# A transformer block with mixer, attention and mixture-of-experts stages

A Trainium2 kernel in Tile, and a series of changes to it. Each change is traced through the code, then its result is given.

Weight units are loaded by `nc.sync.dma_start` into the 18-slot `units` pool, most of them split into a high and a low part (`hi`, `lo`) by ScalarE and VectorE, and multiplied on TensorE into eight PSUM banks. Only the SP queue is scheduled by hand; the other engines' work is ordered by data dependencies, slot releases and the extra `issue_after` edges. Each step of `take` or `take_unit` runs the functions that `post` has made due and then advances the generators in `bg`, so evacuations and side work are traced between matmul groups. In the expert loop `gather` builds inputs in `xs`, `gate_up`, `hidden` and `down` process them, `put_weights` fills `wsel[g]` for four pairs of experts, and `put_back` adds the weighted results to `x`. A `tc.If` handles tokens left over, and the last `put_back` and the final normalisation follow it.

## The inputs

The reference program's inputs, by name, type and shape:

~~~text
x: float32 [1, 256, 1024]
p: float32 [1, 1, 256, 256]
g_mix_pre: float32 [1, 1024]
w_in: float32 [1, 1024, 8192]
w_sgu_s: float32 [1, 8, 128, 128]
b_sgu_s: float32 [1, 8, 128]
g_sgu_v: float32 [1, 1024]
b_sgu_v: float32 [1, 1024]
w_sgu_out: float32 [1, 1024, 1024]
w_dw: float32 [1, 31, 1, 1024]
b_dw: float32 [1, 1024]
g_conv_ln: float32 [1, 1024]
b_conv_ln: float32 [1, 1024]
w_conv_out: float32 [1, 1024, 1024]
w_pool: float32 [1, 4, 256, 256]
s_pool: float32 [1, 1024]
w_pool_out: float32 [1, 1024, 1024]
w_out: float32 [1, 1024, 1024]
g_mix_post: float32 [1, 1024]
g_ffn_pre: float32 [1, 1024]
w_ffn_in: float32 [1, 1024, 5632]
w_ffn_out: float32 [1, 2816, 1024]
g_ffn_post: float32 [1, 1024]
w_ple: float32 [1, 256, 1024]
w_ple_gate: float32 [1, 1024, 1024]
c_2: float32 [1, 1024]
w_ada_2: float32 [1, 1024, 6144]
b_ada_2: float32 [1, 6144]
g_mix_2: float32 [1, 1024]
w_in_2: float32 [1, 1024, 3072]
g_dil_out_2: float32 [1, 512]
g_sb_out_2: float32 [1, 512]
w_out_2: float32 [1, 1024, 1024]
g_ffn_2: float32 [1, 1024]
w_group_2: float32 [1, 1024, 4]
w_expert_2: float32 [1, 1024, 32]
w_gate_2: float32 [1, 32, 1024, 512]
w_up_2: float32 [1, 32, 1024, 512]
w_down_2: float32 [1, 32, 512, 1024]
g_final_2: float32 [1024]
~~~

## The kernel

This version passes the check below. Parts that the changes do not touch are left out, as marked.

~~~python
import math
from contextlib import ExitStack, contextmanager, nullcontext
import numpy as np
import concourse.bass as bass
import concourse.tile as tile
from concourse import mybir
from concourse._compat import with_exitstack
F32 = mybir.dt.float32
F32R = mybir.dt.float32r
BF16 = mybir.dt.bfloat16
AF = mybir.ActivationFunctionType
OP = mybir.AluOpType
AX = mybir.AxisListType
PSUM = bass.MemoryType.PSUM
EPS = 1e-6
NE = 32
NCOL = 128 + 128 + 64 + 32 + 256 + 64 + 32
NATT = 384 + 128 + 2
def _plan():
    seq = []
    seq += [("pz", g) for g in (3, 2)]
    seq += [("conv", j) for j in range(8)]
# ... lines 23 to 64 left out
ROW = [MOE0 + 6 * s[1] + {"eg": 0, "eu": 2, "ed": 4}[s[0]] + s[2] if i >= MOE0 else i
       for i, s in enumerate(PLAN)]
def _cols(w, c0, n):
    k = w.shape[0] // 128
    return w[:, c0 * 128:(c0 + n) * 128].reshape(k, 128, n, 128).transpose(1, 2, 0, 3)
# ... lines 70 to 114 left out
def _vec(v):
    return np.asarray(v).reshape(-1, 128).T
VECS = ["g_mix_pre", "g_mix_post", "g_ffn_pre", "g_ffn_post", "b_dw", "g_conv_ln", "b_conv_ln",
        "s_pool", "g_sgu_v", "b_sgu_v", "g_mix_2", "g_dil_out_2", "g_sb_out_2", "g_ffn_2", "g_final_2", "b_ada_2"]
VOFF = {}
# ... lines 120 to 123 left out
NVEC = _o
NPAR = NVEC + 8 * 31
def _shape_constants():
# ... lines 127 to 144 left out
    first = np.broadcast_to(np.tile(8 * (32 * np.arange(32, dtype=f) + 1), 2)[None], (128, 64))
# ... lines 146 to 149 left out
def _layout(a):
    a = {k: np.asarray(v) for k, v in a.items()}
    ws = np.empty((len(PLAN), 128, 2048), np.float32)
    for i, s in enumerate(PLAN):
        ws[ROW[i]] = _unit(a, s).reshape(128, 2048)
    par = np.concatenate([_vec(a[n]) for n in VECS]
                         + [a["w_dw"][0, :, 0, :].T.reshape(8, 128, 31).transpose(1, 0, 2).reshape(128, 248)], 1)
    cst, att, cnt = _shape_constants()
    c = np.ascontiguousarray
    return {
        "ws": ws,
        "par": c(par),
        "cst": cst,
# ... lines 163 to 172 left out
def bc(ap, shape):
    return ap.to_broadcast(shape)
NS = 18
NH = 8
ASIDE = (2, 5)
@with_exitstack
def block_kernel(ctx: ExitStack, tc: tile.TileContext, A, out):
    nc = tc.nc
    P = 128
    V, S, G, T = nc.vector, nc.scalar, nc.gpsimd, nc.tensor
    last = {}
    def act(out, in_, func, **k):
        ins = S.activation(out, in_, func, **k).ins
        last["act" if func in (AF.Copy, AF.Identity, AF.Square, AF.Abs) else "func"] = ins
        return ins
    def table(func):
        with tc.issue_after(last["func"]):
            S.preload_act_table(func)
    @contextmanager
    def later(ins):
        with tc.issue_after(ins) if ins is not None else nullcontext():
            yield
    def mm(*a, **k):
        last["mm"] = T.matmul(*a, **k).ins
    consts = ctx.enter_context(tc.tile_pool(name="consts", bufs=1))
    units = ctx.enter_context(tc.tile_pool(name="units", bufs=NS))
    tmp = ctx.enter_context(tc.tile_pool(name="tmp", bufs=2))
    first = ctx.enter_context(ExitStack())
    halves = first.enter_context(tc.tile_pool(name="halves", bufs=NH))
    tpool = [first.enter_context(tc.tile_pool(name="wide", bufs=8))]
    psum = ctx.enter_context(tc.tile_pool(name="psum", bufs=8, space=PSUM))
    ctx.enter_context(tc.manual_schedule(engines={mybir.EngineType.SP}))
    live = [0]
    def unit(name, dt=F32):
        live[0] += 1
        assert live[0] <= NS, (name, live)
        return units.tile([P, 2048], dt, name=name, tag="u")
    def free(n=1):
        live[0] -= n
    def ps(name="ps"):
        return psum.tile([P, 512], F32, name=name, tag="ps")
    def t512(name, dt=F32):
        return tpool[0].tile([P, 512], dt, name=name, tag="t")
    def t256(name, dt=F32, shape=(P, 256)):
        return tmp.tile(list(shape), dt, name=name, tag="r", bufs=4)
    def k8(t):
        return t.rearrange("p (k t) -> p k t", k=8)
    def k2v(t):
        return t.rearrange("p (k t) -> p k t", k=2)
    def flat(ap):
        return ap.rearrange("p k t -> p (k t)")
    def over2(r):
        return bc(r[:, None, :], [P, 2, 256])
    st = {"order": 3, "hold": [], "dma": 0, "conv": 0, "use": 0, "cap": 4, "ahead": 2}
    raw, split = {}, {}
    NU = len(PLAN)
    def is_ada(h):
        return h < 2 * NU and PLAN[h // 2][0] == "ada"
    def whole(u):
        m = u - MOE0
        return m < NU - MOE0 - 4 and m % 16 == 9
    def prefetch(upto=-1):
        while st["dma"] < NU and ((len(raw) < st["cap"] and live[0] < NS) or st["dma"] <= upto):
            u = st["dma"]
            raw[u] = unit("raw")
            n = 2 if u == 0 else 1
            for i in range(n):
                c = slice(i * 2048 // n, (i + 1) * 2048 // n)
                nc.sync.dma_start(raw[u][:, c], A["ws"][ROW[u]][:, c])
            st["dma"] += 1
    cond = {}
    def convert():
        h = st["conv"]
        u, i = divmod(h, 2)
        prefetch(u)
        r = raw[u][:, i * 1024:(i + 1) * 1024]
        if is_ada(h):
            col = 2 * PLAN[u][1] + i
            V.scalar_tensor_tensor(r, r, 1.0, cond["c"], op0=OP.mult, op1=OP.mult,
                                   accum_out=mod[:, col:col + 1])
        else:
            lo = halves.tile([P, 1024], F32R, name="lo", tag="h")
            hi = halves.tile([P, 1024], F32R, name="hi", tag="h")
            after = st["hold"].pop(0) if st["hold"] else (None, None)
            with later(after[0]):
                act(hi, r, AF.Copy)
            with later(after[1]):
                st["lo"] = V.tensor_sub(lo, r, hi).ins
            split[h] = (hi, lo)
        if i:
            raw.pop(u)
            free()
        st["conv"] += 1
    def convert_unit(parts=1):
        u = st["mconv"]
        prefetch(u)
        if whole(u):
            split[u] = (raw[u],)
        else:
            hi, lo = unit("hi", F32R), unit("lo", F32R)
            for i in range(parts):
                c = slice(i * 2048 // parts, (i + 1) * 2048 // parts)
                after = st["hold"].pop(0) if st["hold"] else (None, None)
                with later(after[0]):
                    st["hi"] = act(hi[:, c], raw[u][:, c], AF.Copy)
                with later(after[1]):
                    st["lo"] = V.tensor_sub(lo[:, c], raw[u][:, c], hi[:, c]).ins
            split[u] = (hi, lo)
            raw.pop(u)
            free()
        st["mconv"] += 1
    def take_unit(*name):
        u = st["use"]
        assert PLAN[u] == tuple(name), (PLAN[u], name)
        st["use"] = u + 1
        prefetch()
        while st["mconv"] <= min(u + 2, NU - 1):
            convert_unit()
        prefetch()
        for i in range(2):
            st["step"] += 1
            settle()
            pull(st["bg"])
            if not i:
                yield split.pop(u)
        if whole(u):
            raw.pop(u)
            free()
        else:
            free(2)
    def take(*name):
        u = st["use"]
        while PLAN[u][0] == "ada":
            u += 1
        assert PLAN[u] == tuple(name), (PLAN[u], name)
        st["use"] = u + 1
        for h in (2 * u, 2 * u + 1):
            n, k = h, st["ahead"]
            while k and n < 2 * NU - 1:
                n += 1
                k -= not is_ada(n)
            prefetch()
            while st["conv"] <= min(n, 2 * MOE0 - 1):
                convert()
            prefetch()
            st["step"] += 1
            settle()
            pull(st["bg"])
            yield split.pop(h)
    due = []
    st["step"] = 0
    def post(fn, n=1):
        due.append((st["step"] + n, fn))
    def settle(all_=False):
        while due and (all_ or min(d[0] for d in due) <= st["step"]):
            i = min(range(len(due)), key=lambda i: due[i][0])
            fn = due.pop(i)[1]
            with behind():
                fn()
    @contextmanager
    def behind():
        on = st["order"] == 1
        with later(st["hi"] if on else None), later(st["lo"] if on else None):
            yield
    def flush():
        settle(True)
    bg, bg2 = [], []
    st["bg"] = 1
    def pull_from(q, n):
        while q and n > 0:
            try:
                next(q[0])
                n -= 1
            except StopIteration:
                q.pop(0)
    def pull(n=1):
        with later(st["lo"] if st["order"] & 1 else None), later(last["mm"] if st["order"] & 2 else None), behind():
            pull_from(bg, n)
            pull_from(bg2, 1)
    def drain():
        while bg or bg2:
            pull(1000)
    x = k8(unit("x"))
    par = consts.tile([P, NPAR], F32, name="par")
    nc.scalar.dma_start(par, A["par"])
    for k in range(0, 8, 2):
        nc.sync.dma_start(x[:, k:k + 2], A["xt"][:, k:k + 2])
    prefetch()
    cst = consts.tile([P, NCOL], F32, name="cst")
    nc.sync.dma_start(cst, A["cst"])
    wr = consts.tile([P, 8, 36], F32, name="wr")
    nc.sync.dma_start(wr, A["wr"])
    mod = consts.tile([P, 48], F32, name="mod")
    aux1, aux2 = unit("aux1"), unit("aux2")
    swT = aux1[:, :1024].rearrange("p (h i) -> p h i", h=8)
    cnt = aux1[:, 1024:]
    rowb = aux2[:, 1024:]
    def everywhere(dst, src):
        nc.scalar.dma_start(dst, bass.AP(tensor=src.tensor, offset=src.offset, ap=[[0, P], [1, 1024]]))
    nc.sync.dma_start(cnt, A["cnt"])
    def vec(name, k=None):
        o = VOFF[name]
        return par[:, o:o + 8] if k is None else par[:, o + k:o + k + 1]
# ... lines 376 to 382 left out
    ones = consts.tile([P, P], F32, name="ones")
    V.memset(ones, 1.0 / 1024)
    epst = consts.tile([P, 1], F32, name="epst")
    V.memset(epst, EPS)
    one1 = consts.tile([P, P], F32, name="one1")
    V.memset(one1, 1.0)
    def split_act(src, hi, lo):
        act(hi, src, AF.Copy)
        V.tensor_sub(lo, src, hi)
    def square_sum(acc, src, first, last, wait=0, added=1):
        sq = t512("sq")
        st["sq"] = act(sq, src, AF.Square)
# ... lines 395 to 402 left out
        def add():
            for i in range(2):
                mm(acc[:, :256], ones, sq[:, i * 256:(i + 1) * 256], start=j == added - 1 and i == 0,
                   stop=last and i == 1)
        if wait:
            post(add, wait)
        else:
            add()
    def rstd_of(acc, mult=1.0):
        r = t256("rstd")
        act(r, acc[:, :256], AF.Sqrt, bias=epst, scale=mult)
        V.reciprocal(r, r)
        return r
    def fm(dst, w, t0, xh, xl, ks, start=True, stop=True):
        hi, lo = w
        n = len(ks)
        for i, k in enumerate(ks):
            c = slice((t0 + i) * 128, (t0 + i + 1) * 128)
            mm(dst, hi[:, c], xh[:, k], start=start and i == 0, stop=False)
            mm(dst, hi[:, c], xl[:, k], start=False, stop=False)
            mm(dst, lo[:, c], xh[:, k], start=False, stop=stop and i == n - 1)
    K8 = list(range(8))
    def fm2(name, xh, xl, *unit_name):
        p = ps(name)
        for m, w in enumerate(take(*unit_name)):
            fm(p[:, m * 256:(m + 1) * 256], w, 0, xh, xl, K8)
        return p
    def fmk(name, xh, xl, names):
        banks = [ps(name) for _ in names]
        ws = [list(take(*u)) for u in names]
        for k in K8:
            for p, w in zip(banks, ws):
                for m, (hi, lo) in enumerate(w):
                    d = p[:, m * 256:(m + 1) * 256]
                    c = slice(k * 128, (k + 1) * 128)
                    mm(d, hi[:, c], xh[:, k], start=k == 0 and m == 0, stop=False, skip_group_check=True)
                    mm(d, lo[:, c], xh[:, k], start=False, stop=False, skip_group_check=True)
                    mm(d, hi[:, c], xl[:, k], start=False, stop=k == 7, skip_group_check=True)
        return banks
    def tm(dst, xh, xl, k0, start, stop, *unit_name):
        for m, (hi, lo) in enumerate(take(*unit_name)):
            for i in range(2):
                k = k0 + 2 * m + i
                c = slice(i * 512, (i + 1) * 512)
                a, z = start and k == k0, stop and k == k0 + 3
                for tt in range(2):
                    t = slice(tt * 128, (tt + 1) * 128)
                    mm(dst[tt], xh[:, k, t], hi[:, c], start=a, stop=False)
                    mm(dst[tt], xl[:, k, t], hi[:, c], start=False, stop=False)
                    mm(dst[tt], xh[:, k, t], lo[:, c], start=False, stop=z)
    def normed_part(xt, gname, rstd, k2, hi, lo):
        t = t512("nt")
        for i in range(2):
            k = 2 * k2 + i
            V.scalar_tensor_tensor(t[:, i * 256:(i + 1) * 256], xt[:, k], vec(gname, k), rstd,
                                   op0=OP.mult, op1=OP.mult)
        split_act(t, flat(hi[:, 2 * k2:2 * k2 + 2]), flat(lo[:, 2 * k2:2 * k2 + 2]))
    def normed(xt, gname, rstd):
        hi, lo = k8(unit("nh", F32R)), k8(unit("nl", F32R))
        for k2 in range(4):
            normed_part(xt, gname, rstd, k2, hi, lo)
        return hi, lo
    def scaled(xt, gname, ks, hi, lo):
        for k in ks:
            act(hi[:, k], xt[:, k], AF.Copy, scale=vec(gname, k))
            V.scalar_tensor_tensor(lo[:, k], xt[:, k], vec(gname, k), hi[:, k], op0=OP.mult, op1=OP.subtract)
    acc = ps("ss")
    xgh, xgl = k8(unit("xgh", F32R)), k8(unit("xgl", F32R))
# ... lines 471 to 473 left out
    def first_rstd():
        for k2 in range(4):
            square_sum(acc, flat(x[:, 2 * k2:2 * k2 + 2]), k2 == 0, k2 == 3)
        rs.append(rstd_of(acc))
        rs.extend((k8(unit("nh", F32R)), k8(unit("nl", F32R))))
        for k2 in range(4):
            post(lambda k2=k2: normed_part(x, "g_mix_pre", rs[0], k2, *rs[1:]), k2 + 1)
    post(first_rstd, 1)
    def pool_in(g, xh, xl, r=None):
        p = fm2("pz", xh, xl, "pz", g)
        def window():
            zp = k2v(t512("zp"))
            if r is not None:
                V.tensor_tensor(zp, k2v(p), over2(r[0]), op=OP.mult)
            else:
                act(flat(zp), p, AF.Copy)
            src = zp
            for d in range(g + 1):
# ... lines 492 to 498 left out
            G.tensor_tensor(k2v(t), k2v(t), zp, op=OP.subtract)
            post(lambda: split_act(t, flat(plh[:, 2 * g:2 * g + 2]), flat(pll[:, 2 * g:2 * g + 2])), 4)
        post(window, 3 if r is not None and not r else 1)
    for g in (3, 2):
        pool_in(g, xgh, xgl, rs)
# ... lines 504 to 508 left out
    def w_dw(j, k):
        return par[:, NVEC + 31 * j + k:NVEC + 31 * j + k + 1]
    def taps_aside(j):
        act(ca[:, j], ch[:, j], AF.Identity, bias=vec("b_dw", j), scale=w_dw(j, 30))
        for d in range(1, 31):
            t = t256("tap")
            act(t[:, :256 - d], ch[:, j, :256 - d], AF.Copy, scale=w_dw(j, 30 - d))
            G.tensor_tensor(ca[:, j, d:], ca[:, j, d:], t[:, :256 - d], op=OP.add)
            if d % 2 == 0:
                yield
    def taps(j):
        def w(k):
            return w_dw(j, k)
# ... lines 522 to 527 left out
    def mean_of(acc, sums):
        for j, t in enumerate(sums):
            for i in range(2):
                mm(acc[:, :256], ones, t[:, i * 256:(i + 1) * 256], start=j + i == 0, stop=j + i == 2)
# ... lines 532 to 578 left out
        def gated(j=j, p=p):
            sg = t256("sg")
            act(sg, p[:, 256:], AF.Sigmoid)
            V.tensor_mul(ch[:, j], p[:, :256], sg)
            (bg2 if j in ASIDE else bg).append((taps_aside if j in ASIDE else taps)(j))
# ... lines 584 to 594 left out
    bn = tmp.tile([P, 2, 2, 6], F32, name="bn", tag="bn", bufs=1)
# ... lines 596 to 599 left out
        def value(n=n, pv=pv):
            for tt in range(2):
                c = slice(n * 512, (n + 1) * 512)
                act(vt[:, tt, c], pv[tt], AF.Gelu_apprx_tanh)
                V.bn_stats(bn[:, tt, n], vt[:, tt, c])
        post(value)
    ag = tmp.tile([P, 2, 2], F32, name="ag", tag="ag", bufs=1)
    mx = k8(unit("mx"))
    def value_norm():
        for tt in range(2):
            V.bn_aggr(ag[:, tt], bn[:, tt].rearrange("p a b -> p (a b)"))
        act(ag[:, :, 1:2], ag[:, :, 1:2], AF.Sqrt, bias=epst)
        V.reciprocal(ag[:, :, 1:2], ag[:, :, 1:2])
        for tt in range(2):
            V.tensor_scalar(vt[:, tt], vt[:, tt], ag[:, tt, 0:1], ag[:, tt, 1:2], op0=OP.subtract, op1=OP.mult)
# ... lines 615 to 620 left out
        def keep():
            for i in range(2):
                h = 2 * h2 + i
                V.scalar_tensor_tensor(mx[:, h].rearrange("p (n t) -> p n t", n=2),
                                       p[:, i * 256:(i + 1) * 256].rearrange("p (n t) -> p n t", n=2),
                                       vec("g_sgu_v", h), bc(rowb[:, None, h * 128:(h + 1) * 128], [P, 2, 128]),
                                       op0=OP.mult, op1=OP.add)
# ... lines 628 to 631 left out
        def keep():
            for h in range(4):
                c = slice((4 * n + h) * 128, (4 * n + h + 1) * 128)
                V.scalar_tensor_tensor(rowb[:, c], p[:, h * 128:(h + 1) * 128], vec("b_sgu_v", 4 * n + h),
                                       rowb[:, c], op0=OP.mult, op1=OP.add)
# ... lines 637 to 648 left out
            def keep(g=g, p=p):
                for m in range(2):
                    k = 2 * g + m
                    act(pmh[:, k], p[:, m * 256:(m + 1) * 256], AF.Copy, scale=vec("s_pool", k))
                    V.scalar_tensor_tensor(pml[:, k], p[:, m * 256:(m + 1) * 256], vec("s_pool", k), pmh[:, k],
                                           op0=OP.mult, op1=OP.subtract)
            post(keep)
    mg = k8(unit("mg"))
    def gate(b, j, sg):
        p = fm2("pgt", hnh, hnl, "gate", b, j)
        post(lambda: act(sg, p, AF.Sigmoid))
    def branch(b, bh, bl, first=False, last=None):
        if last:
            gates = unit("gates")
# ... lines 663 to 697 left out
        def gated(j=j, p=p):
            t = t512("uv")
            act(t, p, AF.Gelu_apprx_tanh)
            V.tensor_mul(t, t, flat(mx[:, 2 * j:2 * j + 2]))
            split_act(t, flat(uvh[:, 2 * j:2 * j + 2]), flat(uvl[:, 2 * j:2 * j + 2]))
# ... lines 703 to 722 left out
        def inorder(f, *a, **k):
            e = "act" if f is act else "dve"
            with later(before.get(e)):
                i = f(*a, **k)
                before[e] = i if f is act else i.ins
            return before[e]
# ... lines 729 to 745 left out
    for j in range(4):
        p = fm2("po", mgh, mgl, "wo", j)
        o4.append(p)
        post(lambda j=j, p=p: square_sum(acc, p, j == 0, j == 3, wait=1, added=3))
    free(2)
    pw = k8(unit("pw"))
# ... lines 752 to 765 left out
    def upper(k2, x2, inorder):
        for k in (2 * k2, 2 * k2 + 1):
            inorder(act, xh[:, k], x[:, k], AF.Copy, scale=vec("g_ffn_pre", k))
        inorder(act, flat(pw[:, 2 * k2:2 * k2 + 2]), pws[k2], AF.Copy)
        square_sum(acc2, x2, k2 == 0, k2 == 3)
    def lower(k2, inorder):
        for k in (2 * k2, 2 * k2 + 1):
            inorder(V.scalar_tensor_tensor, xl[:, k], x[:, k], vec("g_ffn_pre", k), xh[:, k],
                    op0=OP.mult, op1=OP.subtract)
# ... lines 775 to 787 left out
            def gate_f(p=p, sg=sg):
                V.tensor_tensor(k2v(sg), k2v(p), over2(r), op=OP.mult)
                act(sg, sg, AF.Silu)
            post(gate_f)
            p = fm2("pfu", xh, xl, "fu", j)
            def hidden_f(j=j, p=p, sg=sg):
                V.tensor_tensor(k2v(sg), k2v(sg), over2(r), op=OP.mult)
                V.tensor_mul(sg, p, sg)
                fh, fl = t512("fh", F32R), t512("fl", F32R)
                split_act(sg, fh, fl)
                fs[j] = (fh, fl)
# ... lines 799 to 817 left out
    def upper(k2, x2, inorder):
        last["upper"] = inorder(act, flat(xh[:, 2 * k2:2 * k2 + 2]), x2, AF.Copy)
    def lower(k2, inorder):
        c = slice(2 * k2, 2 * k2 + 2)
        ins = inorder(V.tensor_sub, flat(xl[:, c]), flat(x[:, c]), flat(xh[:, c]))
        if not k2:
            held.append((last["upper"], ins))
# ... lines 825 to 828 left out
    def ple(j, p):
        sg = t512("sg")
        act(sg, p, AF.Sigmoid)
        x2 = flat(x[:, 2 * j:2 * j + 2])
        V.tensor_mul(sg, sg, flat(pw[:, 2 * j:2 * j + 2]))
        V.tensor_add(x2, x2, sg)
        square_sum(acc, x2, j == 0, j == 3, wait=1)
# ... lines 836 to 877 left out
    gm = consts.tile([P, 2, 8], F32, name="gm")
# ... lines 879 to 894 left out
    def project(a):
        t = k8(unit("qk"))
        qk[a] = t
        for j in range(4):
            p = fm2("pq", hh, hl, "qk", a, j)
            post(lambda j=j, p=p: act(flat(t[:, 2 * j:2 * j + 2]), p, AF.Copy,
                                               scale=0.125 if j < 2 else 1.0))
    def project_v(a):
# ... lines 903 to 905 left out
        def keep():
            for tt in range(2):
                V.tensor_copy(vv[:, a, tt], pv[tt])
        post(keep)
    def head(t, h, part):
        r = slice((h % 2) * 64, (h % 2) * 64 + 64)
        return t[r, (0 if part == "q" else 4) + h // 2]
# ... lines 913 to 921 left out
    def wide(name):
        return unit(name).rearrange("p (h c) -> p h c", h=4)
# ... lines 924 to 954 left out
    B = ((0, slice(0, 128)), (1, slice(128, 384)))
    def dilated(hs):
        t = qk[0]
        mx = tmp.tile([P, 4, 2], F32, name="mx", tag="mx", bufs=2)
        den = tmp.tile([P, 4, 2], F32, name="den", tag="den", bufs=2)
# ... lines 960 to 988 left out
        for i, h in enumerate(hs):
# ... lines 990 to 992 left out
            w[h] = e[h]
            act(w[h], p[:, :384], AF.Copy)
        yield
        weighted(0, hs, w)
        free()
    def go(g):
        for _ in g:
            return
    mxh, mxl = {}, {}
    def normed_heads(a, acc):
        r = rstd_of(acc, 2.0)
        for k2 in range(2):
            t = t512("nt")
            for i in range(2):
                k = 2 * k2 + i
                V.scalar_tensor_tensor(t[:, i * 256:(i + 1) * 256], o_all[:, 4 * a + k],
                                       vec("g_sb_out_2" if a else "g_dil_out_2", k), r,
                                       op0=OP.mult, op1=OP.mult)
            h, l = t512("mxh", F32R), t512("mxl", F32R)
            split_act(t, h, l)
            mxh[2 * a + k2], mxl[2 * a + k2] = k2v(h), k2v(l)
    def head_squares(a):
        acc = ps("ss")
        for k2 in range(2):
            square_sum(acc, flat(o_all[:, 4 * a + 2 * k2:4 * a + 2 * k2 + 2]), k2 == 0, k2 == 1)
        return acc
# ... lines 1019 to 1022 left out
    go(d0)
    post(lambda: go(d0), 1)
    post(lambda: go(d1), 2)
    post(lambda: go(d1), 3)
    post(lambda: go(d0), 4)
    post(lambda: go(d1), 6)
    project(1)
    flush()
    s0, s1 = stick(A0), stick(A1)
    go(s0)
    post(lambda: go(s0), 1)
    post(lambda: go(d0), 2)
    post(lambda: go(d1), 4)
    pb = ps("pb")
    for k in range(8):
# ... lines 1038 to 1040 left out
    brow = consts.tile([P, 36], F32, name="brow")
# ... lines 1042 to 1048 left out
    for k4 in range(2):
        p = ps("pb")
        for i in range(4):
# ... lines 1052 to 1054 left out
            mm(p[:, i * 128:(i + 1) * 128], one1, t, start=True, stop=True)
        act(shift[:, k4 * 512:(k4 + 1) * 512], p, AF.Copy)
    project_v(0)
    flush()
    go(s0)
    go(s0)
    go(s1)
    go(s1)
    go(d0)
    go(d1)
    go(s1)
    go(s1)
    acc = head_squares(0)
    with tc.issue_after(last["func"]):
        normed_heads(0, acc)
    project_v(1)
    flush()
    go(s0)
    go(s1)
    normed_heads(1, head_squares(1))
    free(7)
    st["cap"] = 11
    po = [ps("po") for i in range(4)]
    for u in range(4):
        w2 = list(take("wo2", u))
        h, l = mxh[u], mxl[u]
        for m in range(8):
            d = po[m // 2][:, (m % 2) * 256:(m % 2 + 1) * 256]
            c = slice(m * 128, (m + 1) * 128)
            for k, (hi, lo) in enumerate(w2):
                mm(d, hi[:, c], h[:, k], start=(u == 0 and k == 0 and m % 2 == 0), stop=False, skip_group_check=True)
                mm(d, hi[:, c], l[:, k], start=False, stop=False, skip_group_check=True)
                mm(d, lo[:, c], h[:, k], start=False, stop=(u == 3 and k == 1), skip_group_check=True)
    first.close()
    moe = ctx.enter_context(ExitStack())
    pairs = moe.enter_context(tc.tile_pool(name="pairs", bufs=3, reuse_waits="tile"))
    tpool[0] = moe.enter_context(tc.tile_pool(name="wide2", bufs=5, reuse_waits="tile"))
    st["mconv"] = MOE0
    convert_unit(2)
    acc = ps("ss")
    plg = ps("plg")
    for j in range(4):
        for i in range(2):
            k = 2 * j + i
            V.scalar_tensor_tensor(x[:, k], po[j][:, i * 256:(i + 1) * 256], mod[:, 16 + k:17 + k], x[:, k],
                                   op0=OP.mult, op1=OP.add)
        square_sum(acc, flat(x[:, 2 * j:2 * j + 2]), j == 0, j == 3, added=4)
        for k in (2 * j, 2 * j + 1):
            mm(plg[:36, :256], wr[:, k], x[:, k], start=k == 0, stop=k == 7)
    held = [(st["sq"], st["sqadd"]), (st["sq"],)]
    std = t256("std", shape=(1, 256))
    std_ = act(std, acc[0:1, :256], AF.Sqrt, bias=epst[0:1])
    table(AF.Exp)
    lgT = t256("lgT", shape=(36, 256))
    held[1] += (V.tensor_copy(lgT, plg[:36, :256]).ins,)
    ptk = ps("ptk")
    for tt in range(2):
        t = slice(tt * 128, (tt + 1) * 128)
# ... lines 1113 to 1115 left out
        mm(ptk[:, 128 + tt:129 + tt], std[:, t], ident[:1, :1], start=False, stop=True, skip_group_check=True)
    end = last["mm"]
    hth, htl = (unit(n, F32R).rearrange("p (t n) -> p t n", t=2) for n in ("hth", "htl"))
    rt = consts.tile([P, 600], F32, name="rt")
# ... lines 1120 to 1167 left out
    last_pick = picked(1)
    ranked = last["mm"]
    rows = []
    for k4 in range(2):
        for tt in range(2):
            p = ps("pT")
            with tc.issue_after(ranked if k4 else end):
                for i in range(4):
                    mm(p[:, i * 128:(i + 1) * 128], x[:, 4 * k4 + i, tt * 128:(tt + 1) * 128], gains[:, 4 * k4 + i],
                       start=True, stop=True)
            rows.append((k4, tt, p))
    def keep_rows():
        for k4, tt, p in rows:
            c = slice(k4 * 512, (k4 + 1) * 512)
            t = t512("row")
            V.scalar_tensor_tensor(t, p, rk[:, tt:tt + 1], shift[:, c], op0=OP.mult, op1=OP.add)
            split_act(t, hth[:, tt, c], htl[:, tt, c])
# ... lines 1185 to 1193 left out
    def weights():
        V.tensor_tensor(ge, lg[:, :, 0:4], bc(gv[:, :, None], [P, 2, 4]), op=OP.subtract)
        V.tensor_tensor(ge, ge, bc(rk[:, :, None], [P, 2, 4]), op=OP.mult)
        act(ge, ge, AF.Exp)
        V.tensor_tensor(ed, top[:, 1], top[:, 0], op=OP.subtract)
        V.tensor_tensor(ed, ed, rk, op=OP.mult)
        act(ed, ed, AF.Exp)
        V.tensor_tensor(ms, at, end_slot, op=OP.is_lt)
        V.tensor_tensor(jk, pick, bc(ms[:, None], [P, 2, 2, 32]), op=OP.mult)
        V.tensor_reduce(fit, jk, axis=AX.X, op=OP.add)
        V.tensor_reduce(gs, ge, axis=AX.X, op=OP.add)
        V.reciprocal(gs, gs)
        V.tensor_scalar(wt[:, 1], ed, 1.0, None, op0=OP.add)
        V.reciprocal(wt[:, 1], wt[:, 1])
        V.tensor_tensor(wt[:, 0], gs, wt[:, 1], op=OP.mult)
        V.tensor_tensor(wt[:, 1], wt[:, 0], ed, op=OP.mult)
        for q in range(1, 4):
            slg.append(rtile(2, 2))
            V.tensor_scalar(slg[q], sl, -256.0 * q, None, op0=OP.add)
    xg, wsel = {}, {}
    xs = [pairs.tile([P, 8, 2, 192], F32R, name="xs", tag=f"xs{i}", bufs=1) for i in range(2)]
    hsz = [pairs.tile([P, 4, 192], F32R, name="hsz", tag=f"hsz{i}", bufs=1) for i in range(2)]
# ... lines 1216 to 1220 left out
    def gather(g):
        if g % 2 == 0:
            oh = ohs[g // 2] = [pairs.tile([P, 256], F32R, name="oh", tag="oh", bufs=4) for tt in range(2)]
            for tt in range(2):
                t1 = t256("oh1")
                V.tensor_scalar(t1, slot, slg[g // 2][:, 0, tt:tt + 1], None, op0=OP.is_equal)
                last["oh"] = V.scalar_tensor_tensor(oh[tt], slot, slg[g // 2][:, 1, tt:tt + 1], t1,
                                                    op0=OP.is_equal, op1=OP.add).ins
            yield
            yield
        oh = [t[:, (g % 2) * 128:(g % 2 + 1) * 128] for t in ohs[g // 2]]
        for k2 in range(4):
            p = ps("pg")
            for kk in range(2):
                k = 2 * k2 + kk
                for i, h in enumerate((hth, htl)):
                    c = slice(kk * 256 + i * 128, kk * 256 + (i + 1) * 128)
                    for tt in range(2):
                        mm(p[:, c], h[:, tt, k * 128:(k + 1) * 128], oh[tt],
                           start=kk + i + tt == 0, stop=tt == 1, skip_group_check=True)
            def keep(k2=k2, p=p):
                pv = p.rearrange("p (k i a b r) -> p k i a b r", k=2, i=2, a=2, b=2)
                for kk in range(2):
                    o = xs[g % 2][:, 2 * k2 + kk].rearrange("p a (h i r) -> p a h i r", h=3, i=2)
                    last["xg"] = act(o[:, :, 0:3:2], pv[:, kk].rearrange("p i a b r -> p a b i r"), AF.Copy)
            post(keep, 2)
            yield
    def put_weights(g):
        gw = [t512("gw") for tt in range(2)]
        for tt in range(2):
            t = [t256("gw1") for i in range(2)]
            for i in range(2):
                V.tensor_scalar(t[i], slot, slg[g][:, i, tt:tt + 1], wt[:, i, tt:tt + 1],
                                op0=OP.is_equal, op1=OP.mult)
            g4 = gw[tt].rearrange("p (e i r) -> p e i r", e=8, i=2)
            t3 = [v.rearrange("p (e r) -> p e r", e=8) for v in t]
            for i in range(2):
                V.tensor_tensor(g4[:, :, i], t3[0], t3[1], op=OP.add)
            yield
            yield
        for _ in range(6):
            yield
        wsel[g] = pairs.tile([P, 1024], F32, name="ws", tag="ws", bufs=1).rearrange("p (q t) -> p q t", q=4)
        for q2 in range(2):
            p = ps("pw")
            for i in range(2):
                for tt in range(2):
                    q = 2 * q2 + i
                    T.transpose(p[:, i * 256 + tt * 128:i * 256 + (tt + 1) * 128],
                                gw[tt][:, q * 128:(q + 1) * 128], ident)
            post(lambda p=p, q2=q2: act(wsel[g][:, 2 * q2:2 * q2 + 2].rearrange("p q t -> p (q t)"), p,
                                                 AF.Copy), 2)
            yield
    gy = {}
    def rows_times(terms):
        def run(ws):
            for j, w in enumerate(ws):
                for dst, rows, k, a, z in terms:
                    mm(dst, rows if len(ws) > 1 else rows.bitcast(F32), w[:, k * 512:(k + 1) * 512],
                       start=a and j == 0, stop=z and j == len(ws) - 1, skip_group_check=True)
        return run
    pes, gyu = {}, {}
    def window(t, e):
        return t[:, (e % 2) * 64:(e % 2) * 64 + 128]
    def gate_up(e):
        x4 = xs[e // 4 % 2][:, :, e // 2 % 2]
        q, odd = e // 2, e % 2 == 1
        if not odd:
            pes[q] = [ps("pe"), ps("pe")]
        for i, nm in enumerate(("eg", "eu")):
            p = pes[q][i]
            for k2 in range(2):
                for ws in take_unit(nm, e, k2):
                    rows_times([(p, window(x4[:, 4 * k2 + k], e), k, not odd and k2 + k == 0, odd and k2 + k == 4)
                                for k in range(4)])(ws)
        if odd:
            if q % 2 == 0:
                g = unit("gy")
                gy[q], gy[q + 1] = g[:, :1024], g[:, 1024:]
            for i in range(2):
                post(lambda i=i, p=pes[q][i]: act(gy[q][:, i * 512:(i + 1) * 512], p, AF.Copy), i + 2)
    def hidden(q):
        t = gy[q]
# ... lines 1304 to 1310 left out
        def product():
            act(sg, p[:, 0:256], AF.Silu)
            V.tensor_mul(sg, p[:, 256:512], sg)
        def parts():
            act(ho[:, :, 0:3:2, 0], sv, AF.Copy)
            V.tensor_sub(ho[:, :, 0:3:2, 1], sv, ho[:, :, 0:3:2, 0])
        post(product, 2)
# ... lines 1318 to 1320 left out
    def down(e, hs):
        odd = e % 2 == 1
        if not odd:
            pds[:] = [ps("pd"), ps("pd")]
        for k2 in range(2):
            for ws in take_unit("ed", e, k2):
                rows_times([(pds[n], window(hs[:, 2 * k2 + i], e), 2 * i + n, not odd and k2 + i == 0,
                             odd and k2 + i == 2) for i in range(2) for n in range(2)])(ws)
        if odd:
            y = gy[e // 2]
            def keep(pd=list(pds)):
                for n in range(2):
                    if n and e == NE - 1:
                        V.tensor_copy(y[:, n * 512:(n + 1) * 512], pd[n])
                    else:
                        act(y[:, n * 512:(n + 1) * 512], pd[n], AF.Copy)
            post(keep, 2)
    def put_back(qs, after=None):
        for f2 in range(4):
            p = ps("py")
            for i in range(2):
                f = 2 * f2 + i
                for n, q in enumerate(qs):
                    mm(p[:, i * 256:(i + 1) * 256], gy[q][:, f * 128:(f + 1) * 128],
                       wsel[q // 4][:, q % 4], start=n == 0, stop=n == len(qs) - 1)
            def add(f2=f2, p=p):
                for i in range(2):
                    f = 2 * f2 + i
                    V.scalar_tensor_tensor(x[:, f], p[:, i * 256:(i + 1) * 256], mod[:, 40 + f:41 + f], x[:, f],
                                           op0=OP.mult, op1=OP.add)
            if after:
                after(add)
            else:
                post(add, 3)
            yield
        for q in qs:
            gy.pop(q)
            if q % 2:
                free()
    st["hold"] = held
    st["cap"] = 6
    convert_unit(2)
    st["order"] = 1
    keep_rows()
    free()
    for _ in gather(0):
        pass
    flush()
    with tc.issue_after(last["oh"]):
        weights()
    for p in range(NE // 2 + 1):
        if p < NE // 2:
            gate_up(2 * p)
        if p:
            if p == NE // 2:
                flush()
            hs = hidden(p - 1)
            if p == NE // 2:
                flush()
        if p < NE // 2:
            gate_up(2 * p + 1)
            if p % 2 == 0 and p < NE // 2 - 2:
                bg.append(gather(p // 2 + 1))
            if p % 4 == 2:
                bg.append(put_weights(p // 4))
            if p % 2 == 1:
                drain()
        if p:
            for e in (2 * p - 2, 2 * p - 1):
                down(e, hs)
            if p % 4 == 0 and p < NE // 2:
                post(lambda p=p: bg.insert(0, put_back([p - 4, p - 3, p - 2, p - 1])), 3)
            elif p == NE // 2 - 1:
                post(lambda p=p: bg.insert(0, put_back([p - 3, p - 2, p - 1])), 3)
    flush()
    drain()
    flush()
    full = tmp.tile([P, 1], F32, name="full", tag="full", bufs=1)
    V.tensor_reduce(full, fit, axis=AX.XY, op=OP.add)
    pn = ps("pn")
    mm(pn[:1, :1], full, one1[:, 0:1], start=True, stop=True)
    left = tmp.tile([1, 1], mybir.dt.int32, name="left", tag="left", bufs=1)
    V.tensor_scalar(left, pn[:1, :1], -1.0, 512.0, op0=OP.mult, op1=OP.add)
    n_left = nc.values_load(left, min_val=0, max_val=512)
    with tc.If(n_left > 0):
        hx = k8(unit("hx"))
        for k2 in range(4):
            p = ps("pT")
            for i in range(2):
                for tt in range(2):
                    k = 2 * k2 + i
                    for h in (hth, htl):
                        mm(p[:, i * 256 + tt * 128:i * 256 + (tt + 1) * 128],
                           h[:, tt, k * 128:(k + 1) * 128].bitcast(F32), ident, start=i + tt == 0 and h is hth,
                           stop=h is htl, skip_group_check=True)
            act(flat(hx[:, 2 * k2:2 * k2 + 2]), p, AF.Copy)
        wo = tmp.tile([P, 2, 64], F32, name="wo", tag="r", bufs=4)
        V.tensor_scalar(fit, fit, -1.0, 1.0, op0=OP.mult, op1=OP.add)
        V.tensor_tensor(fit, fit, wt, op=OP.mult)
        for i in range(2):
            V.tensor_tensor(wo[:, :, 32 * i:32 * i + 32], pick[:, i], bc(fit[:, i, :, None], [P, 2, 32]), op=OP.mult)
        V.tensor_add(wo[:, :, 0:32], wo[:, :, 0:32], wo[:, :, 32:64])
        woT = tmp.tile([32, 256], F32, name="woT", tag="r", bufs=4)
        p = ps("pT")
        for tt in range(2):
            T.transpose(p[:32, tt * 128:(tt + 1) * 128], wo[:, tt, 0:32], ident)
        V.tensor_copy(woT, p[:32, :256])
        turn = tmp.tile([32, 1], F32, name="turn", tag="turn", bufs=1)
        G.iota(turn, pattern=[[0, 1]], base=0, channel_multiplier=1, allow_small_or_imprecise_dtypes=True)
        sel = tmp.tile([32, P], F32, name="sel", tag="sel", bufs=1)
        wb = tmp.tile([P, 256], F32, name="wb", tag="r", bufs=4)
        xm = k8(unit("xm"))
        with tc.For_i(0, NE, 1) as e:
            wu = [unit("wu") for i in range(6)]
            for i in range(6):
                nc.sync.dma_start(wu[i], A["ws"][bass.ds(MOE0 + 6 * e + i, 1)].rearrange("u p n -> p (u n)"))
            V.tensor_scalar(sel, bc(turn, [32, P]), 0.0, None, op0=OP.is_equal)
            V.tensor_scalar(turn, turn, -1.0, None, op0=OP.add)
# ... lines 1439 to 1444 left out
            for f2 in range(2):
                pp = []
                for i in range(2):
                    p = ps("pe")
                    for m in range(2):
                        f = 2 * f2 + m
                        for k in range(8):
                            c = (k % 4) * 512 + f * 128
                            mm(p[:, m * 256:(m + 1) * 256], wu[2 * i + k // 4][:, c:c + 128], xm[:, k],
                               start=k == 0, stop=k == 7)
                    pp.append(p)
                t = t512("hid")
                act(t, pp[0], AF.Silu)
                V.tensor_mul(t, pp[1], t)
                hid.append(t)
            for d2 in range(4):
                p = ps("pd")
# ... lines 1462 to 1476 left out
    zero = tmp.tile([P, 1], F32, name="zero", tag="full", bufs=1)
    ctx.enter_context(tc.issue_after(act(zero, x[:, 0, 0:1], AF.Sqrt, scale=0.0)))
    V.tensor_add(epst, epst, zero)
    back = []
    for _ in put_back([NE // 2 - 1], back.append):
        pass
    end = last["mm"]
    for f2, add in enumerate(back):
        add()
        with tc.issue_after(end):
            square_sum(acc, flat(x[:, 2 * f2:2 * f2 + 2]), f2 == 0, f2 == 3)
    r = rstd_of(acc)
    for k2 in range(4):
        for k in (2 * k2, 2 * k2 + 1):
            act(x[:, k], x[:, k], AF.Copy, scale=vec("g_final_2", k))
        x2 = x[:, 2 * k2:2 * k2 + 2]
        (G if k2 == 3 else V).tensor_tensor(x2, x2, over2(r), op=OP.mult)
        nc.sync.dma_start(out[:, 2 * k2:2 * k2 + 2], x2)
def kernel(**inputs):
# ... lines 1496 to 1501 left out
    aps = {k[3:-5]: nc.dram_tensor(k, v.shape, _mybir.dt.from_np(v.dtype), kind="ExternalInput").ap()
           for k, v in arrays.items()}
    out = nc.dram_tensor("out_0_dram", (128, 8, 256), F32, kind="ExternalOutput").ap()
    with _tile.TileContext(nc, schedule_with_timeline_sim=True) as tc:
        block_kernel(tc, aps, out)
    r = _run(nc, [arrays], core_ids=[0])
# ... lines 1508 to 1510 left out
~~~

## The check

Each version is built for the chip and then run in the instruction-level simulator with its race detector on. The run must end, and the outputs must be finite and agree with the reference within bounds. A version can fail by a data race (a PSUM bank conflict among them), a semaphore race, a deadlock, NaN or inf, wrong values, a read of memory that it has not written, or a refusal by the build. The simulator fills memory that was never written with NaN and refuses most reads of bytes that still belong to an earlier tile. Tile gives a tile its slot at its first write; tiles of one tag take their slots in the order in which the code first writes them, while other ready work may be reordered; a deadlock over slots is found when the kernel is built.

## Change 1, to the kernel above

~~~diff
--- before.py
+++ after.py
@@ -1088,7 +1088,7 @@
     first.close()
     moe = ctx.enter_context(ExitStack())
     pairs = moe.enter_context(tc.tile_pool(name="pairs", bufs=3, reuse_waits="tile"))
-    tpool[0] = moe.enter_context(tc.tile_pool(name="wide2", bufs=5, reuse_waits="tile"))
+    tpool[0] = moe.enter_context(tc.tile_pool(name="wide2", bufs=4, reuse_waits="tile"))
     st["mconv"] = MOE0
     convert_unit(2)
     acc = ps("ss")
@@ -1368,6 +1368,7 @@
     flush()
     with tc.issue_after(last["oh"]):
         weights()
+    post(lambda: bg.append(put_weights(0)), 16)
     for p in range(NE // 2 + 1):
         if p < NE // 2:
             gate_up(2 * p)
@@ -1402,6 +1403,8 @@
     left = tmp.tile([1, 1], mybir.dt.int32, name="left", tag="left", bufs=1)
     V.tensor_scalar(left, pn[:1, :1], -1.0, 512.0, op0=OP.mult, op1=OP.add)
     n_left = nc.values_load(left, min_val=0, max_val=512)
+    moe.close()
+    tpool[0] = ctx.enter_context(tc.tile_pool(name="wide3", bufs=8))
     with tc.If(n_left > 0):
         hx = k8(unit("hx"))
         for k2 in range(4):
~~~

The change cuts wide2 from five buffers to four, posts an additional put_weights(0) before the expert loop, and closes moe ahead of the tc.If, with t512 then drawing from a new wide3 pool. Two things are to be checked: whether wsel[3] stays intact after moe.close() until the final put_back reads it, and whether four wide2 buffers serve both put_weights(0) runs without a slot deadlock.

`wsel[g]` is a `ws` tile with `bufs=1` in `pairs`, a pool on `moe`. `put_weights(3)`, appended at p = 14, writes the last one. Its readers are `put_back([p - 3, p - 2, p - 1])` at p = 15 and `put_back([NE // 2 - 1], back.append)`, traced after the `tc.If`. A tile is released only after all its accessors, so `moe.close()` leaves the contents intact and the space in `pairs` occupied.

The posted `put_weights(0)` is drained at p = 1 and the second at p = 3, so one `gw` pair is alive at a time. It takes two of the four wide2 buffers. The first `ws` tile has no reader and is released after its two writes.

Inside the `tc.If`, `t = t512("hid")` needs a `wide3` slot. `wide3` takes 8 × 2 KiB and, with both pools of `moe` closed, it lies on the bytes of `pairs`. Its slots wait for the release of `ws`, the release waits for the final `put_back`, that follows the `tc.If`, and the `tc.If`, scheduled as one unit, waits for `hid`. The circle is closed.

Verdict: it deadlocks.

Result: the version deadlocked.

~~~text
DeadlockException: Deadlock detected!
  line 1508, in kernel: with _tile.TileContext(nc, schedule_with_timeline_sim=True) as tc:
~~~

## Change 2, to the kernel above

~~~diff
--- before.py
+++ after.py
@@ -274,7 +274,7 @@
                 c = slice(i * 2048 // parts, (i + 1) * 2048 // parts)
                 after = st["hold"].pop(0) if st["hold"] else (None, None)
                 with later(after[0]):
-                    st["hi"] = act(hi[:, c], raw[u][:, c], AF.Copy)
+                    act(hi[:, c], raw[u][:, c], AF.Copy)
                 with later(after[1]):
                     st["lo"] = V.tensor_sub(lo[:, c], raw[u][:, c], hi[:, c]).ins
             split[u] = (hi, lo)
@@ -326,14 +326,7 @@
     def settle(all_=False):
         while due and (all_ or min(d[0] for d in due) <= st["step"]):
             i = min(range(len(due)), key=lambda i: due[i][0])
-            fn = due.pop(i)[1]
-            with behind():
-                fn()
-    @contextmanager
-    def behind():
-        on = st["order"] == 1
-        with later(st["hi"] if on else None), later(st["lo"] if on else None):
-            yield
+            due.pop(i)[1]()
     def flush():
         settle(True)
     bg, bg2 = [], []
@@ -346,7 +339,7 @@
             except StopIteration:
                 q.pop(0)
     def pull(n=1):
-        with later(st["lo"] if st["order"] & 1 else None), later(last["mm"] if st["order"] & 2 else None), behind():
+        with later(st["lo"] if st["order"] & 1 else None), later(last["mm"] if st["order"] & 2 else None):
             pull_from(bg, n)
             pull_from(bg2, 1)
     def drain():
@@ -1260,7 +1253,9 @@
             yield
         for _ in range(6):
             yield
-        wsel[g] = pairs.tile([P, 1024], F32, name="ws", tag="ws", bufs=1).rearrange("p (q t) -> p q t", q=4)
+        if not g:
+            wsel["u"] = unit("ws").rearrange("p (g q t) -> p g q t", g=2, q=4)
+        wsel[g] = wsel["u"][:, g % 2]
         for q2 in range(2):
             p = ps("pw")
             for i in range(2):
@@ -1348,17 +1343,14 @@
                     f = 2 * f2 + i
                     V.scalar_tensor_tensor(x[:, f], p[:, i * 256:(i + 1) * 256], mod[:, 40 + f:41 + f], x[:, f],
                                            op0=OP.mult, op1=OP.add)
-            if after:
-                after(add)
-            else:
-                post(add, 3)
+            (after or post)(add)
             yield
         for q in qs:
             gy.pop(q)
             if q % 2:
                 free()
     st["hold"] = held
-    st["cap"] = 6
+    st["cap"] = 5
     convert_unit(2)
     st["order"] = 1
     keep_rows()
@@ -1368,6 +1360,7 @@
     flush()
     with tc.issue_after(last["oh"]):
         weights()
+    post(lambda: bg.append(put_weights(0)), 16)
     for p in range(NE // 2 + 1):
         if p < NE // 2:
             gate_up(2 * p)
@@ -1381,8 +1374,8 @@
             gate_up(2 * p + 1)
             if p % 2 == 0 and p < NE // 2 - 2:
                 bg.append(gather(p // 2 + 1))
-            if p % 4 == 2:
-                bg.append(put_weights(p // 4))
+            if p % 4 == 2 and p // 4 < 3:
+                bg.append(put_weights(p // 4 + 1))
             if p % 2 == 1:
                 drain()
         if p:
@@ -1402,6 +1395,8 @@
     left = tmp.tile([1, 1], mybir.dt.int32, name="left", tag="left", bufs=1)
     V.tensor_scalar(left, pn[:1, :1], -1.0, 512.0, op0=OP.mult, op1=OP.add)
     n_left = nc.values_load(left, min_val=0, max_val=512)
+    moe.close()
+    tpool[0] = ctx.enter_context(tc.tile_pool(name="wide3", bufs=8))
     with tc.If(n_left > 0):
         hx = k8(unit("hx"))
         for k2 in range(4):
~~~

The change drops behind(), moves wsel into two halves of one unit, runs put_weights a group earlier, posts add sooner, lowers cap to 5 and replaces wide2 by wide3 before the tc.If. Two things are to be checked: whether each wsel half survives, moe.close() included, until put_back has read it, and whether live stays within NS and units slots free in order with ws held.

`unit("ws")` is called once, for g = 0, and group g uses half `g % 2`. `put_weights(0)` is drained at p = 1; groups 1, 2 and 3 are appended at p = 2, 6 and 10 and drained at 3, 7 and 11. The `put_back` of groups 0, 1 and 2 is drained at p = 5, 9 and 13. Half 0 is thus read at 5 and rewritten at 7, half 1 read at 9 and rewritten at 11, and the tracked read-before-write dependency keeps that order. Nothing rewrites `wsel[3]`. Its unit lies in `units`, which is on `ctx`, so `moe.close()` does not touch it. All readers of `pairs` and wide2 tiles precede the close, so `wide3` waits for nothing behind the `tc.If`.

`prefetch` adds a unit ahead only while `len(raw) < st["cap"]`. A cap of 5 gives up one unit and `ws` takes one, so the sum is unchanged. Each `free` reached in the expert loop stands behind the freed tile's last reader, so a new unit waits only for earlier work. Dropping `behind()` removes edges, and posting `add` sooner frees `py` banks sooner.

Verdict: it passes the check.

Result: the version passed the check.

## Change 3, to the kernel above

~~~diff
--- before.py
+++ after.py
@@ -1088,7 +1088,7 @@
     first.close()
     moe = ctx.enter_context(ExitStack())
     pairs = moe.enter_context(tc.tile_pool(name="pairs", bufs=3, reuse_waits="tile"))
-    tpool[0] = moe.enter_context(tc.tile_pool(name="wide2", bufs=5, reuse_waits="tile"))
+    tpool[0] = moe.enter_context(tc.tile_pool(name="wide2", bufs=4, reuse_waits="tile"))
     st["mconv"] = MOE0
     convert_unit(2)
     acc = ps("ss")
@@ -1368,6 +1368,7 @@
     flush()
     with tc.issue_after(last["oh"]):
         weights()
+    post(lambda: bg.append(put_weights(0)), 16)
     for p in range(NE // 2 + 1):
         if p < NE // 2:
             gate_up(2 * p)
@@ -1381,8 +1382,8 @@
             gate_up(2 * p + 1)
             if p % 2 == 0 and p < NE // 2 - 2:
                 bg.append(gather(p // 2 + 1))
-            if p % 4 == 2:
-                bg.append(put_weights(p // 4))
+            if p % 4 == 2 and p // 4 < 3:
+                bg.append(put_weights(p // 4 + 1))
             if p % 2 == 1:
                 drain()
         if p:
~~~

The change cuts wide2 from five buffers to four and issues each put_weights one group earlier, the first by a post before the expert loop. Two things are to be checked: whether put_back's reads of wsel[g] can finish before the write of wsel[g + 1] needs the single ws buffer, and whether four wide2 buffers cover the gw pair and every other t512 tile alive with it.

`put_weights(1)` is appended at p = 2 and drained at p = 3, while `put_back([p - 4, p - 3, p - 2, p - 1])` for group 0 is posted at p = 4. The copy into `wsel[1]` is therefore traced before the reads of `wsel[0]`, and with `bufs=1` it waits for them. Only the SP queue keeps code order, so ready ScalarE work passes this copy. While it waits it holds two `pw` banks of eight, which leaves banks for `pe`, `pd`, `pg` and `py`. The group 0 `put_back` needs `gy[0]` to `gy[3]`, `wsel[0]` and a bank, none of which comes from `wsel[1]`. It finishes and releases the buffer. Groups 2 and 3 repeat this at p = 6 and 10.

`put_weights(0)` is drained at p = 1 and each later group one iteration after its append, so one `gw` pair is alive. Its two buffers are released by the transposes, which need `ident`, `gw` and a bank, and no further wide2 slot. Two buffers remain. Inside the `tc.If`, `hid` takes two of four.

Verdict: it passes the check.

Result: the version passed the check.

## Change 4, on top of change 2

~~~diff
--- before.py
+++ after.py
@@ -1066,7 +1066,7 @@
     go(s1)
     normed_heads(1, head_squares(1))
     free(7)
-    st["cap"] = 11
+    st["cap"] = 10
     po = [ps("po") for i in range(4)]
     for u in range(4):
         w2 = list(take("wo2", u))
@@ -1081,7 +1081,7 @@
     first.close()
     moe = ctx.enter_context(ExitStack())
     pairs = moe.enter_context(tc.tile_pool(name="pairs", bufs=3, reuse_waits="tile"))
-    tpool[0] = moe.enter_context(tc.tile_pool(name="wide2", bufs=5, reuse_waits="tile"))
+    tpool[0] = moe.enter_context(tc.tile_pool(name="wide2", bufs=4, reuse_waits="tile"))
     st["mconv"] = MOE0
     convert_unit(2)
     acc = ps("ss")
~~~

The change lowers the prefetch cap around the wo2 stage from 11 to 10 and cuts wide2 from five buffers to four. Two things are to be checked: whether the t512 tiles alive together, the gw pair of put_weights among them, always find a slot among four wide2 buffers, and whether prefetch with cap 10 still loads each raw unit in an order that lets units slots free.

In the residual stage four `square_sum` calls draw one `sq` each, four tiles for four buffers. `keep_rows` draws four `row` tiles in turn, each read by the `split_act` beside it. `put_weights(0)` is drained at p = 1 and groups 1, 2 and 3 at p = 3, 7 and 11, so only one `gw` pair is alive. It holds two buffers and leaves two. Its transposes need `gw`, `ident` and a PSUM bank, but no other wide2 slot, so the pair is always released. After `moe.close()` the `hid` and `sq` tiles come from `wide3`.

`prefetch` counts `st["dma"]` upwards and SP issues its loads in that order, the same order in which `st["conv"]` and `st["mconv"]` consume them. `or st["dma"] <= upto` loads the unit being converted whatever the cap says, so a cap of 10 only delays a load that would run ahead. Fewer raw units are live, so `assert live[0] <= NS` has more room. `free()` follows the conversion and `free(2)` follows the matmuls, so a load's slot depends only on earlier work.

Verdict: it passes the check.

Result: the version passed the check.

## Change 5, to the kernel above

~~~diff
--- before.py
+++ after.py
@@ -1348,10 +1348,7 @@
                     f = 2 * f2 + i
                     V.scalar_tensor_tensor(x[:, f], p[:, i * 256:(i + 1) * 256], mod[:, 40 + f:41 + f], x[:, f],
                                            op0=OP.mult, op1=OP.add)
-            if after:
-                after(add)
-            else:
-                post(add, 3)
+            (after or post)(add)
             yield
         for q in qs:
             gy.pop(q)
~~~

The change replaces put_back's branch by (after or post)(add), so that add in the expert loop is posted one step ahead instead of three. Two things are to be checked: whether add, issued one step after its matmuls, can wait for p without blocking vector work that those matmuls depend on, and whether the final put_back still hands its adds to back.append rather than to post.

In `take_unit` each step runs `settle()` before `pull(st["bg"])`. An `add` posted with the default `n=1` is due at the next step and is traced behind the matmuls into its `p`. Those matmuls need `gy[q]`, `wsel[q // 4]` and a PSUM bank. In the loop `gy` is written by ScalarE copies; the one `V.tensor_copy` puts half of the last `down` result into `gy[15]`, and only the final `put_back` reads that result. The vector work behind `wsel`, the `gw` products, is drained before the `put_back` is posted. The Trainium skill's PSUM page calls VectorE's queue strict FIFO, so a waiting `add` holds what stands behind it. Everything its matmuls need stands ahead of it, and no wait leads back. The `py` bank is also freed sooner than with three steps.

In the loop `put_back` is called without `after`, so `None or post` gives `post`. The final call passes `back.append`, a bound method, which is true even while the list is empty. All four adds therefore land in `back`, and `for f2, add in enumerate(back)` runs them.

Verdict: it passes the check.

Result: the version passed the check.

## Change 6, to the kernel above

~~~diff
--- before.py
+++ after.py
@@ -1402,6 +1402,8 @@
     left = tmp.tile([1, 1], mybir.dt.int32, name="left", tag="left", bufs=1)
     V.tensor_scalar(left, pn[:1, :1], -1.0, 512.0, op0=OP.mult, op1=OP.add)
     n_left = nc.values_load(left, min_val=0, max_val=512)
+    moe.close()
+    tpool[0] = ctx.enter_context(tc.tile_pool(name="wide3", bufs=8))
     with tc.If(n_left > 0):
         hx = k8(unit("hx"))
         for k2 in range(4):
~~~

The change closes moe just before the tc.If and makes t512 draw from a new eight-buffer pool, wide3, from there on. Two things are to be checked: whether wsel[3], allocated in pairs, keeps its slot and contents until the final put_back after the tc.If reads it, and whether every other tile used after moe.close() lies outside pairs and wide2.

`put_weights(3)`, appended at p = 14, writes `wsel[3]` into the single `ws` buffer of `pairs`. It is read by `put_back([p - 3, p - 2, p - 1])` and then by `put_back([NE // 2 - 1], back.append)`, whose matmuls take `wsel[3][:, 3]` and are traced after the `tc.If`. A release depends on all accessors of a tile, so the slot and the contents stay until those matmuls. At `moe.close()` the pool `pairs` is therefore still occupied.

Of the other tiles, `hth`, `htl` and `gy[15]` come from `unit` and lie in `units`. `xs` and `gw` have their last readers before the close. Only `wsel[3]` crosses it.

`wide3` asks for 8 × 2 KiB = 16 KiB and, with both pools of `moe` closed, it lies on the bytes of `pairs`. Its first printed tile is `t512("hid")`, inside the `tc.If`. That slot waits for the release of `ws`; the release waits for the final `put_back`; the final `put_back` stands behind the `tc.If`; and the `tc.If`, one scheduling unit, cannot finish without `hid`. No step of the four can start.

Verdict: it deadlocks.

Result: the version deadlocked.

~~~text
DeadlockException: Deadlock detected!
  line 1507, in kernel: with _tile.TileContext(nc, schedule_with_timeline_sim=True) as tc:
~~~

## Change 7, on top of change 4

~~~diff
--- before.py
+++ after.py
@@ -1253,9 +1253,7 @@
             yield
         for _ in range(6):
             yield
-        if not g:
-            wsel["u"] = unit("ws").rearrange("p (g q t) -> p g q t", g=2, q=4)
-        wsel[g] = wsel["u"][:, g % 2]
+        wsel[g] = pairs.tile([P, 1024], F32, name="ws", tag="ws", bufs=1).rearrange("p (q t) -> p q t", q=4)
         for q2 in range(2):
             p = ps("pw")
             for i in range(2):
@@ -1343,14 +1341,17 @@
                     f = 2 * f2 + i
                     V.scalar_tensor_tensor(x[:, f], p[:, i * 256:(i + 1) * 256], mod[:, 40 + f:41 + f], x[:, f],
                                            op0=OP.mult, op1=OP.add)
-            (after or post)(add)
+            if after:
+                after(add)
+            else:
+                post(add, 3)
             yield
         for q in qs:
             gy.pop(q)
             if q % 2:
                 free()
     st["hold"] = held
-    st["cap"] = 5
+    st["cap"] = 6
     convert_unit(2)
     st["order"] = 1
     keep_rows()
~~~

The change allocates wsel[g] again as a single-buffer ws tile in pairs, posts put_back's add three steps ahead, and raises cap from 5 to 6. Two things are to be checked: whether wsel[3] remains valid after moe.close() for the final put_back, and whether put_back's reads of wsel[g] can finish before the earlier-issued put_weights(g + 1) needs the one ws buffer.

`wsel[g]` now lies in `pairs`, on `moe`, with one `ws` buffer. `put_weights(3)` is appended at p = 10 and drained at p = 11. Its tile is read by `put_back([p - 3, p - 2, p - 1])`, posted at p = 15, and by `put_back([NE // 2 - 1], back.append)`, traced after the `tc.If`. The version it starts from calls `moe.close()` before that `tc.If`. The tile keeps its contents, since it is released only after its last reader, but so does it keep `pairs` from being given back.

The copy into `wsel[g + 1]` is traced before the reads of `wsel[g]`. It holds two `pw` banks of eight while it waits, and `put_back` of group g needs only `gy`, `wsel[g]` and one of the other banks. That wait ends.

The wait at `wide3` does not. With both pools of `moe` closed, its 16 KiB lie on the bytes of `pairs`. `t512("hid")` inside the `tc.If` waits for `ws`, `ws` waits for the final `put_back`, and the final `put_back` waits behind the `tc.If` that contains `hid`. The circle is complete.

Verdict: it deadlocks.

Result: the version deadlocked.

~~~text
DeadlockException: Deadlock detected!
  line 1501, in kernel: with _tile.TileContext(nc, schedule_with_timeline_sim=True) as tc:
~~~
